# A change to a kernel

A Trainium2 kernel in raw Bass for eight cores. Each change is traced through the code before it is run; then its result is given, and at the end why.

## The inputs

From the reference program:

~~~python
D_MODEL = 1024
BATCH = 8
SEQ = 2048
DEPTH = 1
DEC_BATCH = 128
DEC_SEQ = 1
EXPAND = 2
D_MIX = EXPAND * D_MODEL
W_A = D_MIX // 2
W_B = D_MIX - W_A
CONV_WIDTH = 31
B_HEADS = 8
B_HEAD_DIM = W_B // B_HEADS
CHUNK = 128
D_IN = 3 * W_A + 3 * W_B
EPS = 1e-6
def setup_inputs(seed: int = 0) -> dict:
    key = jax.random.key(seed)
    ks = jax.random.split(key, 16)
    f32 = jnp.float32
    x_prompt = jax.random.normal(ks[0], (BATCH, SEQ, D_MODEL), f32)
    x_sample = jax.random.normal(ks[1], (DEC_BATCH, DEC_SEQ, D_MODEL), f32)
    state_conv = 0.5 * jax.random.normal(ks[2], (DEPTH, DEC_BATCH, CONV_WIDTH - 1, W_A), f32)
    norm_g = 1.0 + 0.01 * jax.random.normal(ks[3], (DEPTH, D_MODEL), f32)
    w_in = jax.random.normal(ks[4], (DEPTH, D_MODEL, D_IN), f32) * D_MODEL ** -0.5
    conv_w = jax.random.normal(ks[5], (DEPTH, CONV_WIDTH, W_A), f32) * CONV_WIDTH ** -0.5
    conv_b = 0.01 * jax.random.normal(ks[6], (DEPTH, W_A), f32)
    a_ln_g = 1.0 + 0.01 * jax.random.normal(ks[7], (DEPTH, W_A), f32)
    a_ln_b = 0.01 * jax.random.normal(ks[8], (DEPTH, W_A), f32)
    b_ln_g = 1.0 + 0.01 * jax.random.normal(ks[9], (DEPTH, W_B), f32)
    b_ln_b = 0.01 * jax.random.normal(ks[10], (DEPTH, W_B), f32)
    w_s = jax.random.normal(ks[11], (DEPTH, B_HEADS, CHUNK, CHUNK), f32) * CHUNK ** -0.5
    b_s = 1.0 + 0.01 * jax.random.normal(ks[12], (DEPTH, B_HEADS, CHUNK), f32)
    w_out = jax.random.normal(ks[13], (DEPTH, D_MIX, D_MODEL), f32) * (0.5 * D_MIX ** -0.5)
    final_g = 1.0 + 0.01 * jax.random.normal(ks[14], (D_MODEL,), f32)
    return {"x_prompt": x_prompt, "x_sample": x_sample, "state_conv": state_conv,
            "norm_g": norm_g, "w_in": w_in, "conv_w": conv_w, "conv_b": conv_b,
            "a_ln_g": a_ln_g, "a_ln_b": a_ln_b, "b_ln_g": b_ln_g, "b_ln_b": b_ln_b,
            "w_s": w_s, "b_s": b_s, "w_out": w_out, "final_g": final_g}
~~~

## The kernel

This version passes the check below. Parts that the changes do not touch are left out, as marked.

~~~python
import numpy as np
from contextlib import ExitStack
import concourse.bass as bass
import concourse.mybir as mybir
from concourse.bass_utils import run_bass_kernel_spmd
F32 = mybir.dt.float32
BF16 = mybir.dt.bfloat16
AF = mybir.ActivationFunctionType
ALU = mybir.AluOpType
AX = mybir.AxisListType
D = 1024
DIN = 6144
CW = 31
EPS = 1e-6
N_CORES = 8
SEQ = 2048
NS = 16
NTOK = SEQ + NS
PH = 16
# ... lines 20 to 22 left out
class Pairs:
    def __init__(self, tiles):
# ... lines 25 to 27 left out
        self.of = {}
    def take(self, eng, key, *release):
        i = self.n % len(self.tiles)
        self.n += 1
        for sem, value in self.held[i]:
            eng.wait_ge(sem, value)
        self.held[i] = [release[j:j + 2] for j in range(0, len(release), 2)]
        self.of[key] = self.tiles[i]
        return self.tiles[i]
V_PE = [0, 1, 2, 3, 4, 5, 6, 7, 8, 9, 16, 10, 15, 11, 12, 13, 14]
V_ORDER = [0, 1, 2, 3, 4, 5, 6, 7, 8, 9, 10, 15, 16, 11, 12, 13, 14]
O_PE = [0, 1, 2, 3, 4, 5, 6, 7, 16, 8, 9, 10, 11, 12, 13, 14, 15]
O_ORDER = [0, 1, 2, 3, 4, 5, 6, 7, 8, 9, 16, 10, 11, 12, 13, 14, 15]
# ... lines 41 to 47 stand in the diff
def bf16_of(tile):
    return tile[:].bitcast(BF16)
def tile_of(n):
    return n * 128, (128 if n < 16 else NS)
def build_program():
# ... lines 53 to 66 left out
    fgB_d = din("fgB", [128, D])
# ... lines 68 to 70 left out
    y_d = dout("y", [SEQ, D])
# ... lines 72 to 77 left out
    with es:
        base = 8320
        place = {"at": base}
        def at(name, off, shape, dt):
            return nc.alloc_sbuf_tensor_at("s_" + name, list(shape), dt, offset=off)
# ... lines 83 to 87 left out
        def new(name, shape, dt=F32):
            n = 4 if dt == F32 else 2
            for s in shape[1:]:
                n *= s
            return at(name, region(n), shape, dt)
        def sem(name):
            return es.enter_context(nc.semaphore(name))
        r_xt = base
        xT = new("xT", [128, 8, NTOK], BF16)
        r2 = region(34816)
        r3 = region(32768)
        mixA = new("mixA", [128, 8, NTOK], BF16)
        r5 = region(33024)
        ring = new("ring", [128, 4, 8, 256], BF16)
        tb = region(12288)
        rl = region(4096)
        Cm = new("Cm", [128, 8, 128])
        wsT = new("wsT", [128, 8, 128], BF16)
        aS = new("aS", [NS, D])
        ident = new("ident", [128, 128], BF16)
        ones = new("ones", [128, 128], BF16)
        vec = new("vec", [128, 56])
        M8 = new("M8", [128, 8])
        mhalf = new("mhalf", [128, 16])
        coef = new("coef", [128, 16])
        sel = new("sel", [128, 4, 16], BF16)
        vnT = new("vnT", [128, 8, NS])
        slS = new("slS", [128, 8, NS], BF16)
        yt = new("yt", [128, 2, 8, 128], BF16)
        smx = new("smx", [128, 51])
# ... lines 118 to 124 stand in the diff
        vhat = at("vhat", r2, [128, 16, D], BF16)
        wst = at("wst", r3, [128, 4, 2048], F32)
        st = at("st", r3, [120, 2, D], F32)
# ... lines 128 to 130 left out
        WO = at("WO", r3, [128, 16, D], BF16)
        T = at("T", r5, [128, 2, 8, 8, LAGS], BF16)
# ... lines 133 to 139 stand in the diff
        mixB = at("mixB", r5, [128, 8, NTOK], BF16)
        xh = at("xh", tb, [128, 4, D], BF16)
        junk = at("junk", tb + 8192, [128, D], BF16)
# ... lines 143 to 151 left out
        aS4 = at("aS4", r3 + 31744, [128, 256], F32)
        vhatS = at("vhatS", tb + 8192, [NS, D], BF16)
        tS = at("tS", rl, [NS, D], F32)
# ... lines 155 to 160 stand in the diff
        ng, alg, alb, blg, blb, ws00, bs0 = (vec[:, 8 * i:8 * i + 8] for i in range(7))
        xss, xms, xr = smx[:, 0:17], smx[:, 17:34], smx[:, 34:51]
        vbn = smv[:, 0:204].rearrange("p (t k) -> p t k", k=12)
        vmv = smv[:, 204:238].rearrange("p (t k) -> p t k", k=2)
        vr, vnb = smv[:, 238:255], smv[:, 255:272]
        lbn = sml[:, 0:192].rearrange("p (t k) -> p t k", k=12)
# ... lines 167 to 173 stand in the diff
        d_ws = sem("d_ws")
        d_bs = sem("d_bs")
        d_xf = [sem("d_xf%d" % i) for i in range(8)]
# ... lines 177 to 197 left out
        d_yo = [sem("d_yo%d" % i) for i in range(4)]
# ... lines 199 to 208 left out
        pe_yts = sem("pe_yts")
        pe_o = sem("pe_o")
        pe_oh = sem("pe_oh")
        act_ss = sem("act_ss")
        act_xt = sem("act_xt")
        act_sg = sem("act_sg")
# ... lines 215 to 218 left out
        act_gb = sem("act_gb")
        act_nrm = sem("act_nrm")
        act_ln = sem("act_ln")
# ... lines 222 to 227 stand in the diff
        dve_xt = sem("dve_xt")
        dve_wc = sem("dve_wc")
        dve_cm = sem("dve_cm")
# ... lines 231 to 244 left out
        dve_mb = sem("dve_mb")
# ... lines 246 to 251 left out
        dve_slf = sem("dve_slf")
        dve_os = sem("dve_os")
        dve_ya = sem("dve_ya")
# ... lines 255 to 260 stand in the diff
        pool_x = sem("pool_x")
        pool_cs = sem("pool_cs")
# ... lines 263 to 266 left out
        pool_y = sem("pool_y")
        block = es.enter_context(nc.Block())
        @block.tensor
        def _(pe):
            def warm(n, i=3):
                for _ in range(n):
                    pe.matmul(out=pairs.tiles[i][:, 512:1024], lhsT=ones[:], rhs=ones[:, 0:1].broadcast_to([128, 512]),
                              start=True, stop=True)
            def x_transposes(p):
                col, n, t0, nt = PARTS[p]
                if nt == 2:
                    bk = bf16_of(pairs.take(pe, ("xt", p, 0), act_xt, p + 1, dve_xt, p + 1))
                    halves = [bk[:, 0:1024], bk[:, 1024:2048]]
                else:
                    halves = [bf16_of(pairs.take(pe, ("xt", p, 0), act_xt, p + 1)),
                              bf16_of(pairs.take(pe, ("xt", p, 1), dve_xt, p + 1))]
                if p == 0:
                    pe.wait_ge(pool_c, 2)
                for i in range(nt):
                    t = t0 + i
                    pe.wait_ge(dve_xh, t + 1)
                    for k in range(8):
                        c = (k % 4) * n + i * 128
                        ins = pe.transpose(out=halves[k // 4][:, c:c + 128], in_=xh[:, t % 4, k * 128:(k + 1) * 128],
                                           identity=ident[:])
                    ins.then_inc(pe_xt, 1)
            def x_transposes_sample():
                bk = bf16_of(pairs.take(pe, "xts", act_xt, 7))
                pe.wait_ge(dve_xh, 17)
                for k in range(8):
                    ins = pe.transpose(out=bk[:, k * 16:k * 16 + NS], in_=xh[0:NS, 0, k * 128:(k + 1) * 128],
                                       identity=ident[0:NS, 0:NS])
                ins.then_inc(pe_xt, 1)
            def feature_major(bk, s, col, n):
                for j in range(2):
                    for k in range(8):
                        ins = pe.matmul(out=bk[:, j * 512:j * 512 + n], lhsT=ring[:, s, k, j * 128:(j + 1) * 128],
                                        rhs=xT[:, k, col:col + n], start=(k == 0), stop=(k == 7))
                return ins
            def gate(s, p):
                i = G_ORDER.index((s, p))
                bk = pairs.take(pe, ("g", s, p), act_sg, i + 1)
                if p == 0:
                    pe.wait_ge(dve_wc, s + 1)
                if s == 0:
                    pe.wait_ge(act_xt, p + 1)
                    if p < 6:
                        pe.wait_ge(dve_xt, p + 1)
                feature_major(bk, s, PARTS[p][0], PARTS[p][1]).then_inc(pe_g, 1)
            def row_sums():
# ... lines 317 to 319 left out
                for half in range(2):
                    ins = pe.matmul(out=bk[:, half * 512:(half + 1) * 512], lhsT=ones[:],
                                    rhs=wsT[:, 4 * half:4 * half + 4, :].rearrange("p h t -> p (h t)"),
                                    start=True, stop=True)
                ins.then_inc(pe_rs, 1)
            def conv_in(c2, u):
# ... lines 326 to 333 left out
                if u == 8:
                    for k in range(8):
                        w = ring[:, s:s + 2, k, :] if c2 else vW2[:, :, k, :]
                        for j in range(4):
                            ins = pe.matmul(out=bk[32 * j:32 * j + NS, 0:128], lhsT=xT[:, k, SEQ:NTOK],
# ... lines 339 to 341 left out
                for j in range(2):
                    for k in range(8):
                        w = ring[:, s:s + 2, k, :] if c2 else vW2[:, :, k, :]
                        ins = pe.matmul(out=bk[:, j * 512:(j + 1) * 512], lhsT=xT[:, k, 2 * u + j:SEQ:PH], rhs=w,
                                        start=(k == 0), stop=(k == 7))
                ins.then_inc(pe_a, 1)
            def conv(c2, q):
# ... lines 349 to 354 left out
                for g in range(8):
                    for d in range(3):
                        ins = pe.matmul(out=bk[:, g * 128:(g + 1) * 128],
# ... lines 358 to 361 left out
            def v_tile(n):
                t = V_PE[n]
                if t == 16:
                    bk = pairs.take(pe, ("v", t), act_raw, 1)
                    for k in range(8):
                        for j in range(4):
                            w = ring[:, 2 + j, k, :] if j < 2 else vW2[:, j - 2, k, :]
                            ins = pe.matmul(out=bk[32 * j:32 * j + NS, 0:256], lhsT=xT[:, k, SEQ:NTOK], rhs=w,
# ... lines 370 to 378 left out
                for half in range(2):
                    for k in range(8):
                        w = ring[:, 2:4, k, :] if half == 0 else vW2[:, :, k, :]
                        ins = pe.matmul(out=bk[0:P, half * 512:(half + 1) * 512], lhsT=xT[:, k, col:col + P], rhs=w,
                                        start=(k == 0), stop=(k == 7))
                ins.then_inc(pe_v, 1)
            def v_transposes_sample():
                bk = bf16_of(pairs.take(pe, "vt", dve_vt, 1))
                pe.wait_ge(act_vh, V_ORDER.index(16) + 1)
                for h in range(8):
                    ins = pe.transpose(out=bk[:, h * 16:h * 16 + NS], in_=vhatS[0:NS, h * 128:(h + 1) * 128],
                                       identity=ident[0:NS, 0:NS])
                ins.then_inc(pe_vt, 1)
# ... lines 392 to 398 left out
            def spatial(h, j):
# ... lines 400 to 402 left out
                for i in range(8):
                    ins = pe.matmul(out=bk[:, i * 128:(i + 1) * 128], lhsT=vhat[:, 8 * j + i, h * 128:(h + 1) * 128],
                                    rhs=wsT[:, h, :], start=True, stop=True, skip_group_check=True)
                ins.then_inc(pe_gt, 1)
            def sample_conv():
# ... lines 408 to 410 left out
                for half in range(2):
                    for g in range(4):
                        ins = pe.matmul(out=bk[0:NS, half * 512:(half + 1) * 512], lhsT=sel[0:120, g, :],
                                        rhs=prod[:, g, half * 512:(half + 1) * 512], start=(g == 0), stop=(g == 3))
                ins.then_inc(pe_sc, 1)
            def y_transposes_sample():
                bk = bf16_of(pairs.take(pe, "yts", dve_slf, 1))
                pe.wait_ge(dve_sl, 5)
                for c in range(8):
                    ins = pe.transpose(out=bk[:, c * 16:c * 16 + NS], in_=YS[0:NS, c * 128:(c + 1) * 128],
                                       identity=ident[0:NS, 0:NS])
                ins.then_inc(pe_yts, 1)
            def out_proj(n):
                t = O_PE[n]
                if t == 16:
                    bk = pairs.take(pe, ("o", t), dve_os, 1)
                    for k in range(16):
                        m = mixA if k < 8 else mixB
                        for j in range(4):
                            ins = pe.matmul(out=bk[32 * j:32 * j + NS, 0:256], lhsT=m[:, k % 8, SEQ:NTOK],
                                            rhs=WO[:, k, 256 * j:256 * j + 256], start=(k == 0), stop=(k == 15))
                    ins.then_inc(pe_o, 1)
                    return
                col, P = tile_of(t)
                bk = pairs.take(pe, ("o", t), dve_ya, O_ORDER.index(t) + 1)
# ... lines 436 to 439 left out
                for half in range(2):
                    for k in range(16):
                        if n == 0 and half == 0 and k % 2 == 0:
                            pe.wait_ge(d_wo[k // 2], 16)
                        if half == 0 and k == 8:
                            pe.wait_ge(dve_mb, 36 + t // 4)
# ... lines 446 to 454 stand in the diff
            warm(8)
            gate(0, 0)
            warm(10)
            x_transposes(1)
# ... lines 459 to 480 stand in the diff
            x_transposes(5)
            gate(2, 4)
# ... lines 483 to 503 left out
            for h in range(8):
                for b in range(4):
# ... lines 506 to 520 stand in the diff
                P = tile_of(t)[1]
                act.wait_ge(d_xf[t % 8], 16 * (t // 8 + 1))
                if t:
                    act.wait_ge(act_ss, t)
                act.activation(out=junk[0:P, :], in_=xf[0:P, t % 8, :], func=AF.Square,
                               accum_out=xss[0:P, t:t + 1]).then_inc(act_ss, 1)
            def x_out(p):
                col, n, t0, nt = PARTS[p]
                act.wait_ge(pe_xt, t0 + nt)
                if p == 0:
                    act.wait_ge(d_vec, 16)
                bk = bf16_of(pairs.of["xt", p, 0])
                for k in range(4):
                    ins = act.activation(out=xT[:, k, col:col + n], in_=bk[:, k * n:(k + 1) * n], func=AF.Copy,
                                         scale=ng[:, k:k + 1])
                ins.then_inc(act_xt, 1)
            def x_out_sample():
                act.wait_ge(pe_xt, 17)
                bk = bf16_of(pairs.of["xts"])
                for k in range(8):
                    ins = act.activation(out=xT[:, k, SEQ:NTOK], in_=bk[:, k * 16:k * 16 + NS], func=AF.Copy,
                                         scale=ng[:, k:k + 1])
                ins.then_inc(act_xt, 1)
            def gate(s, p):
                col, n = PARTS[p][0:2]
                act.wait_ge(pe_g, G_ORDER.index((s, p)) + 1)
                act.activation(out=mixA[:, 2 * s:2 * s + 2, col:col + n],
                               in_=pairs.of["g", s, p][:].rearrange("p (a b) -> p a b", a=2)[:, :, 0:n],
                               func=AF.Silu).then_inc(act_sg, 1)
            def tanh(c2, u):
# ... lines 551 to 555 left out
                if u < 8:
                    act.activation(out=th[:, n % 2, :, :], in_=bk[:].rearrange("p (a b) -> p a b", a=2)[:, :, 0:256],
                                   func=AF.Tanh, scale=0.5).then_inc(act_th, 1)
                else:
                    act.activation(out=th[:, n % 2, 0, 0:64], in_=bk[:, 0:64], func=AF.Tanh, scale=0.5).then_inc(act_th, 1)
            def last_rows(j):
                act.wait_ge(d_csp, 32 * (6 + j))
                act.activation(out=rowsf[96:128, :, :].rearrange("q p (g c) -> q g p c", c=8),
                               in_=X[96:128, 1, 16 * j:16 * j + 16, :].rearrange("q g (p c) -> q g p c", c=8),
                               func=AF.Copy, scale=0.5).then_inc(act_cs, 1)
            def v_raw(n):
                act.wait_ge(dve_bn, 2 * n + 2)
                act.activation(out=vraw[:], in_=pairs.of["v", 15][:], func=AF.Copy).then_inc(act_raw, 1)
            def v_raw_sample():
# ... lines 570 to 572 left out
                act.activation(out=vS4[:], in_=pairs.of["v", 16][:, 0:256], func=AF.Copy).then_inc(act_raw, 1)
            def v_norm(n):
                t = V_ORDER[n]
                P = tile_of(t)[1]
# ... lines 577 to 590 left out
                act.activation(out=out, in_=pairs.of["v", t][:] if t < 16 else vrawS[:], func=AF.Identity, scale=vr[0:P, t:t + 1],
                               bias=vnb[0:P, t:t + 1]).then_inc(act_vh, 1)
            def head_gate(h, b):
# ... lines 594 to 600 left out
                act.activation(out=sgb[:, n % 2, 0:cols], in_=pairs.of["b", h, b][:, 0:cols],
                               func=AF.Silu).then_inc(act_gb, 1)
            def conv_norm(f):
                if f == 8:
                    act.wait_ge(dve_ln, 2)
                act.activation(out=Y[:, :, f, :], in_=Y[:, :, f, :], func=AF.Identity, scale=lr[:, f:f + 1],
                               bias=lnb[:, f:f + 1]).then_inc(act_nrm, 1)
            def ln_silu(i):
# ... lines 609 to 614 left out
                act.activation(out=sl[:, i % 2, :].rearrange("p (b f) -> p b f", f=8),
                               in_=turned[i % 2][c].rearrange("p f b -> p b f"), func=AF.Silu, scale=alg[:, c:c + 1],
                               bias=alb[:, c:c + 1]).then_inc(act_ln, 1)
            def ln_silu_sample():
                act.wait_ge(dve_slf, 2)
                act.activation(out=slS[:], in_=slf[:], func=AF.Silu).then_inc(act_lns, 1)
            def y_square_last():
# ... lines 622 to 631 stand in the diff
                if n:
                    act.wait_ge(act_ys, n)
                act.activation(out=yjunk[0:P, :], in_=yb[0:P, n % 4, :], func=AF.Square,
                               accum_out=yss[0:P, n:n + 1]).then_inc(act_ys, 1)
            act.dma_start(out=vec[:], in_=vec_d).then_inc(d_vec, 16)
            act.wait_ge(pool_c, 3)
            act.activation(out=yss[:, 0:1], in_=mhalf[:, 0:1], func=AF.Silu)
            mean_square(0)
            mean_square(1)
            x_out(0)
            mean_square(2)
# ... lines 643 to 675 stand in the diff
            gate(0, 4)
            mean_square(16)
            gate(1, 4)
            x_out(5)
# ... lines 680 to 699 left out
            for h in range(8):
                for b in range(4):
# ... lines 702 to 705 left out
                    if h == 1 and b == 0:
                        conv_norm(14)
                        conv_norm(15)
# ... lines 709 to 715 stand in the diff
                    conv_norm(12)
                    conv_norm(13)
# ... lines 718 to 725 stand in the diff
                P = tile_of(t)[1]
                dve.wait_ge(act_ss, t + 1)
                dve.tensor_scalar(out=xms[0:P, t:t + 1], in0=xss[0:P, t:t + 1], scalar1=1.0 / D, scalar2=EPS,
                                  op0=ALU.mult, op1=ALU.add).then_inc(dve_ms, 1)
            def x_apply(t):
                P = tile_of(t)[1]
# ... lines 732 to 734 left out
                dve.tensor_scalar(out=xh[0:P, t % 4, :], in0=xf[0:P, t % 8, :], scalar1=xr[0:P, t:t + 1], scalar2=None,
                                  op0=ALU.mult).then_inc(dve_xh, 1)
            def weight_cast(s):
                dve.wait_ge(d_wst[s], 16)
                dve.tensor_copy(out=ring[:, s, :, :].rearrange("p k j -> p (k j)"),
                                in_=wst[:, s, :]).then_inc(dve_wc, 1)
            def x_out(p):
                col, n, t0, nt = PARTS[p]
                dve.wait_ge(pe_xt, t0 + nt)
                if p == 0:
                    dve.wait_ge(d_vec, 16)
                bk = bf16_of(pairs.of["xt", p, 0])[:, 1024:2048] if nt == 2 else bf16_of(pairs.of["xt", p, 1])
                for k in range(4):
                    ins = dve.tensor_scalar(out=xT[:, 4 + k, col:col + n], in0=bk[:, k * n:(k + 1) * n],
                                            scalar1=ng[:, 4 + k:5 + k], scalar2=None, op0=ALU.mult)
                ins.then_inc(dve_xt, 1)
            def conv_in(c2, u):
# ... lines 752 to 761 left out
                if u == 8:
                    dve.scalar_tensor_tensor(out=aS4[:, 64 * c2:64 * (c2 + 1)], in0=th[:, n % 2, 0, 0:64], scalar=1.0,
                                             in1=bk[:, 64:128], op0=ALU.add, op1=ALU.mult).then_inc(dve_x, 1)
                    return
                for j in range(2):
                    p = 2 * u + j
                    dve.scalar_tensor_tensor(out=X[:, c2 % 2, :, p * 8:(p + 1) * 8],
                                             in0=th[:, n % 2, j, :].rearrange("p (g c) -> p g c", c=8), scalar=1.0,
                                             in1=bk[:, j * 512 + 256:(j + 1) * 512].rearrange("p (g c) -> p g c", c=8),
                                             op0=ALU.add, op1=ALU.mult).then_inc(dve_x, 1)
            def conv_matrix(i):
# ... lines 773 to 778 left out
                for c in range(8):
                    ins = dve.tensor_scalar(out=T[:, i % 2, :, c, :],
                                            in0=Wl[:, c2 % 2, q * n:(q + 1) * n].rearrange("p (g l) -> p g l", l=LAGS),
                                            scalar1=M8[:, c:c + 1], scalar2=None, op0=ALU.mult)
                ins.then_inc(dve_t, 1)
            def conv_out(i):
# ... lines 785 to 794 left out
                dve.tensor_tensor(out=Y[:, c // 128, :, j:j + 64].rearrange("p f (g c) -> p g f c", c=8),
                                  in0=pairs.of["cv", i][:].rearrange("p (g c f) -> p g f c", f=PH, c=8),
                                  in1=cbB[:, c:c + 64].rearrange("p (g c) -> p g c", c=8).unsqueeze(2)
                                  .broadcast_to([128, 8, PH, 8]), op=ALU.add).then_inc(dve_y, 1)
            def v_stats(n):
                t = V_ORDER[n]
                P = tile_of(t)[1]
# ... lines 802 to 829 left out
            def conv_norm_scale():
# ... lines 831 to 834 left out
                dve.tensor_scalar(out=lmv[:, :, 1], in0=lmv[:, :, 1], scalar1=EPS, scalar2=None,
                                  op0=ALU.add).then_inc(dve_ln, 1)
            def conv_norm_shift():
                dve.wait_ge(pool_l, 1)
                dve.scalar_tensor_tensor(out=lnb[:], in0=lmv[:, :, 0], scalar=-1.0, in1=lr[:], op0=ALU.mult,
                                         op1=ALU.mult).then_inc(dve_ln, 1)
                dve.wait_ge(dve_ln, 2)
            def conv_norm(f):
                dve.tensor_scalar(out=Y[:, :, f, :], in0=Y[:, :, f, :], scalar1=lr[:, f:f + 1], scalar2=lnb[:, f:f + 1],
                                  op0=ALU.mult, op1=ALU.add).then_inc(dve_nrm, 1)
            def head_u(h, b):
                n = h * 5 + b
                dve.wait_ge(act_gb, n + 1)
                if n >= 2:
                    dve.wait_ge(dve_mb, n - 1)
# ... lines 850 to 852 left out
                dve.tensor_tensor(out=ug[:, n % 2, 0:cols], in0=pairs.of["b", h, b][:, 512:512 + cols],
                                  in1=sgb[:, n % 2, 0:cols], op=ALU.mult).then_inc(dve_ug, 1)
            def spatial(h, b):
# ... lines 856 to 860 left out
                if i >= 2:
                    dve.wait_ge(dve_mb, (i - 2) // 4 * 5 + (i - 2) % 4 + 1)
                gk = pairs.of["gt", h, b // 2]
                dve.scalar_tensor_tensor(
# ... lines 865 to 867 left out
                    op0=ALU.mult, op1=ALU.add).then_inc(dve_tm, 1)
            def head_mix(h, b):
                n, i = h * 5 + b, h * 4 + b
                dve.wait_ge(dve_ug, n + 1)
                if b < 4:
                    dve.wait_ge(dve_tm, i + 1)
                    dve.tensor_tensor(out=mixB[:, h, 512 * b:512 * (b + 1)], in0=tm[:, i % 2, :], in1=ug[:, n % 2, :],
                                      op=ALU.mult).then_inc(dve_mb, 1)
                else:
                    if h == 0:
                        dve.wait_ge(dve_vt, 2)
                    dve.tensor_tensor(out=mixB[:, h, SEQ:NTOK], in0=vnT[:, h, :], in1=ug[:, n % 2, 0:NS],
                                      op=ALU.mult).then_inc(dve_mb, 1)
            def sample_products(g):
# ... lines 882 to 884 left out
                dve.tensor_tensor(out=prod[:, g, :], in0=st[:, g % 2, :], in1=cw30[:], op=ALU.mult).then_inc(dve_pr, 1)
            def sample_taps():
# ... lines 887 to 889 left out
                dve.tensor_tensor(out=tS[:], in0=pairs.of["sc"][0:NS, :], in1=cbB[0:NS, :], op=ALU.add).then_inc(dve_sc, 1)
            def sample_last_tap():
                dve.wait_ge(d_w30, 16)
                dve.wait_ge(d_as, 64)
                dve.tensor_tensor(out=w30B[:], in0=w30B[:], in1=aS[:], op=ALU.mult).then_inc(dve_lt, 1)
                dve.wait_ge(dve_lt, 1)
                dve.tensor_tensor(out=w30B[:], in0=w30B[:], in1=tS[:], op=ALU.add).then_inc(dve_lt, 1)
            def sample_norm_scale():
                dve.wait_ge(dve_lt, 2)
                for half in range(2):
                    dve.bn_stats(out=sms[0:NS, 6 * half:6 * half + 6],
                                 in_=w30B[:, half * 512:(half + 1) * 512]).then_inc(dve_sl, 1)
# ... lines 902 to 904 left out
                dve.tensor_scalar(out=sms[0:NS, 13:14], in0=sms[0:NS, 13:14], scalar1=EPS, scalar2=None,
                                  op0=ALU.add).then_inc(dve_sl, 1)
            def sample_norm():
# ... lines 908 to 913 stand in the diff
                    i = 2 * c + half
                    dve.wait_ge(act_ln, i + 1)
                    dve.tensor_tensor(out=m[:, :, 8 * half:8 * half + 8],
                                      in0=sl[:, half, :].rearrange("p (b f) -> p b f", f=8),
                                      in1=m[:, :, 8 * half:8 * half + 8], op=ALU.mult).then_inc(dve_ma, 1)
            def y_add(n):
                P = tile_of(O_ORDER[n])[1]
                t = O_ORDER[n]
                if t < 16:
                    dve.wait_ge(pe_o, O_PE.index(t) + 1)
# ... lines 924 to 926 left out
                dve.tensor_tensor(out=yb[0:P, n % 4, :], in0=pairs.of["o", t][:] if t < 16 else oS[:],
                                  in1=yb[0:P, n % 4, :], op=ALU.add).then_inc(dve_ya, 1)
            def y_sample_out():
                dve.wait_ge(pe_o, O_PE.index(16) + 1)
                dve.tensor_copy(out=oS4[:], in_=pairs.of["o", 16][:, 0:256]).then_inc(dve_os, 1)
            def y_last():
                bk = pairs.of["o", 15]
                dve.wait_ge(pe_oh, 1)
# ... lines 935 to 954 stand in the diff
                dve.tensor_scalar(out=yms[0:P, n:n + 1], in0=yss[0:P, n:n + 1], scalar1=1.0 / D, scalar2=EPS,
                                  op0=ALU.mult, op1=ALU.add).then_inc(dve_ym, 1)
            def y_apply(n):
                P = tile_of(O_ORDER[n])[1]
                dve.wait_ge(pool_y, n + 1)
                if n == 0:
                    dve.wait_ge(d_fg, 16)
                dve.scalar_tensor_tensor(out=yb[0:P, n % 4, :], in0=yb[0:P, n % 4, :], scalar=yr[0:P, n:n + 1],
                                         in1=fgB[0:P, :], op0=ALU.mult, op1=ALU.mult).then_inc(dve_yf, 1)
            for t in range(2):
                x_scale(t)
                x_apply(t)
            weight_cast(0)
            x_out(0)
            for t in (2, 3):
                x_scale(t)
# ... lines 971 to 982 stand in the diff
            x_out(3)
            dve.wait_ge(pool_c, 2)
            dve.tensor_reduce(out=M8[:], in_=ident[:].rearrange("p (j c) -> p c j", c=8), axis=AX.X,
                              op=ALU.add).then_inc(dve_c, 1)
            dve.wait_ge(dve_c, 1)
            dve.tensor_scalar(out=M8[:], in0=M8[:], scalar1=0.5, scalar2=None, op0=ALU.mult).then_inc(dve_c, 1)
            dve.tensor_tensor(out=coef[:, 0:8], in0=ws00, in1=blg, op=ALU.mult).then_inc(dve_c, 1)
            dve.tensor_tensor(out=coef[:, 8:16], in0=ws00, in1=blb, op=ALU.mult).then_inc(dve_c, 1)
# ... lines 991 to 998 stand in the diff
            x_apply(16)
            for g in range(4):
# ... lines 1001 to 1005 left out
            for h in range(8):
                dve.scalar_tensor_tensor(out=Cm[:, h, :], in0=pairs.of["rs"][:, h * 128:(h + 1) * 128],
                                         scalar=blb[:, h:h + 1], in1=Cm[:, h, :], op0=ALU.mult,
                                         op1=ALU.add).then_inc(dve_cm, 1)
# ... lines 1010 to 1021 left out
            dve.tensor_scalar(out=aS4[:], in0=aS4[:], scalar1=0.5, scalar2=None, op0=ALU.mult).then_inc(dve_as, 1)
# ... lines 1023 to 1033 left out
            for h in range(8):
                for b in range(4):
# ... lines 1036 to 1053 left out
                        conv_norm(7)
                        sample_last_tap()
                    if h == 2 and b == 1:
# ... lines 1057 to 1075 stand in the diff
            for n in range(16):
                if O_ORDER[n] == 8:
                    y_sample_out()
# ... lines 1079 to 1083 left out
        def _(pool):
# ... lines 1085 to 1097 left out
            def last_rows(c2, j):
# ... lines 1099 to 1106 left out
                pool.tensor_scalar(out=rowsf[96:128, :, :].rearrange("q p (g c) -> q g p c", c=8),
                                   in0=X[96:128, c2 % 2, 16 * j:16 * j + 16, :].rearrange("q g (p c) -> q g p c", c=8),
                                   scalar1=0.5, scalar2=None, op0=ALU.mult).then_inc(pool_cs, 1)
# ... lines 1110 to 1128 left out
            for t in range(17):
                P = tile_of(t)[1]
# ... lines 1131 to 1141 left out
            pool.wait_ge(pe_g, G_ORDER.index((1, 6)) + 1)
            load_slot(6, 0)
            load_slot(7, 1)
            pool.wait_ge(pe_g, G_ORDER.index((3, 6)) + 1)
# ... lines 1146 to 1164 left out
            for n in range(17):
                t = V_ORDER[n]
                P = tile_of(t)[1]
# ... lines 1168 to 1191 left out
            for n in range(17):
                P = tile_of(O_ORDER[n])[1]
# ... lines 1194 to 1196 left out
        def _(sp):
            def load_x(t):
                P = tile_of(t)[1]
# ... lines 1200 to 1203 left out
            def load_gate(s):
                sp.dma_start(out=wst[:, s, :], in_=win_d[s]).then_inc(d_wst[s], 16)
# ... lines 1206 to 1237 left out
            def load_y(n):
                t = O_ORDER[n]
                col, P = tile_of(t)
                if n >= 4:
                    sp.wait_ge(d_yo[n % 4], 16 * (n // 4))
                sp.dma_start(out=yb[0:P, n % 4, :], in_=x_d[col:col + P, :] if t < 16 else xs_d).then_inc(d_yb[n % 4], 16)
            def store_y(n):
                t = O_ORDER[n]
                col, P = tile_of(t)
                sp.wait_ge(dve_yf, n + 1)
                sp.dma_start(out=y_d[col:col + P, :] if t < 16 else ys_d, in_=yb[0:P, n % 4, :]).then_inc(d_yo[n % 4], 16)
            load_x(0)
            load_x(1)
            load_gate(0)
# ... lines 1252 to 1260 stand in the diff
            for t in range(8, 17):
                load_x(t)
            sp.dma_start(out=wsf[:].rearrange("p h t -> p (h t)"), in_=wsT_d).then_inc(d_ws, 16)
# ... lines 1264 to 1301 left out
            sp.dma_start(out=fgB[:], in_=fgB_d).then_inc(d_fg, 16)
            for n in range(16):
# ... lines 1304 to 1306 left out
                        sp.dma_start(out=oS[:, 256 * j:256 * j + 256], in_=oS4[32 * j:32 * j + NS, :]).then_inc(d_os, 16)
                store_y(n)
# ... lines 1309 to 1315 stand in the diff
            sp.wait_ge(d_css, 16)
            sp.wait_ge(d_shift, 16)
# ... lines 1318 to 1320 left out
def _host_layout(inp):
# ... lines 1322 to 1324 left out
    def rows(v, n):
        return np.ascontiguousarray(np.broadcast_to(np.asarray(v, f).reshape(1, 1024), (n, 1024)))
# ... lines 1327 to 1342 left out
    vec = np.concatenate([pc(inp[k][0]) for k in ("norm_g", "a_ln_g", "a_ln_b", "b_ln_g", "b_ln_b")]
                         + [np.broadcast_to(ws[:, 0, 0].reshape(1, 8), (128, 8)),
                            np.broadcast_to(bs[:, 0].reshape(1, 8), (128, 8))], 1)
# ... lines 1346 to 1384 left out
~~~

## The check

Each version is built for the chip and then run in the instruction-level simulator with its race detector on. The run must end, and the outputs must be finite and agree with the reference within bounds. A version can fail by a data race, a semaphore race, a deadlock, NaN or inf, wrong values, a read of memory that it has not written, or a refusal by the build. The simulator fills memory that was never written with NaN and refuses most reads of bytes that still belong to an earlier tile.

## Change 1, to the kernel above

~~~diff
--- before.py
+++ after.py
@@ -41,7 +41,7 @@
 CHUNKS = {(1, 3): 0, (2, 2): 1, (3, 0): 2, (3, 3): 3, (4, 2): 4, (5, 0): 5, (5, 3): 6, (6, 2): 7}
 PARTS = [(0, 256, 0, 2), (256, 256, 2, 2), (512, 256, 4, 2), (768, 256, 6, 2), (1024, 512, 8, 4), (1536, 512, 12, 4),
          (SEQ, NS, 16, 1)]
-G_ORDER = [(0, 0), (1, 0), (0, 1), (1, 1), (2, 0), (2, 1), (3, 0), (3, 1), (0, 2), (1, 2), (2, 2), (3, 2), (0, 3), (1, 3),
+G_ORDER = [(0, 0), (1, 0), (0, 1), (1, 1), (2, 0), (0, 2), (1, 2), (2, 1), (2, 2), (3, 0), (3, 1), (3, 2), (0, 3), (1, 3),
            (2, 3), (3, 3), (0, 4), (1, 4), (2, 4), (3, 4), (0, 5), (1, 5), (0, 6), (1, 6), (2, 5), (3, 5), (2, 6), (3, 6)]
 def x_count(c2, u):
     return c2 * 17 + min(2 * u + 2, 17)
@@ -118,7 +118,7 @@
         smv = new("smv", [128, 17 * 12 + 17 * 2 + 34])
         sml = new("sml", [128, 16 * 12 + 16 * 2 + 32])
         sms = new("sms", [128, 16])
-        smy = new("smy", [128, 53])
+        smy = new("smy", [128, 54])
         xf = at("xf", r2, [128, 8, D], F32)
         X = at("X", r2, [128, 2, NG, 128], BF16)
         XT = at("XT", r2 + 16384, [128, 2, NG, NBK + 16], BF16)
@@ -133,7 +133,7 @@
         Wl = at("Wl", r5 + 12288, [128, 2, NG * LAGS], BF16)
         vW2 = at("vW2", r5 + 18432, [128, 2, 8, 256], BF16)
         cbB = at("cbB", r5 + 26720, [128, D], F32)
-        slf = at("slf", r5 + 24768, [128, 8, NS], F32)
+        slf = at("slf", r5 + 28896, [128, 8, NS], F32)
         yt2 = at("yt2", r5 + 28896, [128, 2, 8, 128], BF16)
         w30B = at("w30B", r5 + 22624, [NS, D], F32)
         YS = at("YS", r5 + 26720, [NS, D], BF16)
@@ -155,6 +155,7 @@
         sl = at("sl", rl, [128, 2, D], BF16)
         yb = at("yb", r_xt, [128, 4, D], F32)
         fgB = at("fgB", r_xt + 16384, [128, D], F32)
+        ylz = at("ylz", r_xt + 27648, [128, D], F32)
         yjunk = at("yjunk", r_xt + 20480, [128, D], BF16)
         oS4 = at("oS4", r_xt + 22528, [128, 256], F32)
         oS = at("oS", r_xt + 23552, [NS, D], F32)
@@ -167,7 +168,7 @@
         lmv = sml[:, 192:224].rearrange("p (t k) -> p t k", k=2)
         lr, lnb = sml[:, 224:240], sml[:, 240:256]
         yss, yms, yr = smy[:, 0:17], smy[:, 17:34], smy[:, 34:51]
-        ylast, yhalf = smy[:, 51:52], smy[:, 52:53]
+        ylast, yhalf = smy[:, 51:53], smy[:, 53:54]
         turned = [[yt[:, j], yt2[:, j]] + [Y[:, c, 8 * j:8 * j + 8, :] for c in range(6)] for j in range(2)]
         pairs = Pairs([es.enter_context(nc.psum_tensor("pp%d" % i, [128, 1024], F32)) for i in range(4)])
         d_vec = sem("d_vec")
@@ -222,6 +223,7 @@
         act_lns = sem("act_lns")
         act_ys = sem("act_ys")
         act_yh = sem("act_yh")
+        act_yf = sem("act_yf")
         dve_c = sem("dve_c")
         dve_ms = sem("dve_ms")
         dve_xh = sem("dve_xh")
@@ -255,6 +257,7 @@
         dve_yh = sem("dve_yh")
         dve_ym = sem("dve_ym")
         dve_yf = sem("dve_yf")
+        dve_yz = sem("dve_yz")
         pool_c = sem("pool_c")
         pool_ws = sem("pool_ws")
         pool_z = sem("pool_z")
@@ -446,9 +449,17 @@
                         m = mixA if k < 8 else mixB
                         ins = pe.matmul(out=bk[0:P, half * 512:(half + 1) * 512], lhsT=m[:, k % 8, col:col + P],
                                         rhs=WO[:, k, half * 512:(half + 1) * 512], start=(k == 0), stop=(k == 15))
-                    if n == 16 and half == 0:
-                        ins.then_inc(pe_oh, 1)
                 ins.then_inc(pe_o, 1)
+            def out_proj_last():
+                bk = pairs.take(pe, ("o", 15), dve_ya, 17)
+                bk2 = pairs.take(pe, ("o", "last"), dve_ya, 17)
+                pe.wait_ge(dve_mb, 39)
+                for c, n, out in ((0, 512, bk[:, 0:512]), (512, 256, bk[:, 512:768]), (768, 256, bk2[:, 0:256])):
+                    for k in range(16):
+                        m = mixA if k < 8 else mixB
+                        ins = pe.matmul(out=out, lhsT=m[:, k % 8, 1920:2048], rhs=WO[:, k, c:c + n],
+                                        start=(k == 0), stop=(k == 15))
+                    ins.then_inc(pe_oh if c < 768 else pe_o, 1)
             pe.wait_ge(pool_c, 3)
             warm(28)
             x_transposes(0)
@@ -459,22 +470,22 @@
             gate(1, 0)
             gate(0, 1)
             gate(1, 1)
+            x_transposes(2)
+            pe.wait_ge(act_sg, 2)
+            warm(3)
             gate(2, 0)
-            gate(2, 1)
-            pe.wait_ge(act_sg, 5)
-            warm(4, 2)
-            x_transposes(2)
-            warm(3, 2)
-            gate(3, 0)
-            gate(3, 1)
             gate(0, 2)
             gate(1, 2)
+            gate(2, 1)
+            gate(2, 2)
+            gate(3, 0)
             x_transposes(3)
-            gate(2, 2)
+            gate(3, 1)
             gate(3, 2)
-            for s in range(3):
-                gate(s, 3)
+            gate(0, 3)
+            gate(1, 3)
             x_transposes(4)
+            gate(2, 3)
             gate(3, 3)
             gate(0, 4)
             gate(1, 4)
@@ -506,15 +517,16 @@
                     if b % 2 == 0 and h:
                         spatial(h, b // 2)
                     head_in(h, b)
+                    if b == 0 and h == 5:
+                        y_transposes_sample()
                     if b == 0 and h == 0:
                         spatial(0, 0)
                     if b == 2 and h == 0:
                         spatial(0, 1)
                 head_in(h, 4)
-                if h == 4:
-                    y_transposes_sample()
-            for n in range(17):
+            for n in range(16):
                 out_proj(n)
+            out_proj_last()
         @block.scalar
         def _(act):
             def mean_square(t):
@@ -622,10 +634,17 @@
                 act.wait_ge(dve_yh, 1)
                 act.wait_ge(act_ys, 16)
                 act.activation(out=yjunk[:, 0:512], in_=yb[:, 0, 0:512], func=AF.Square,
-                               accum_out=ylast[:]).then_inc(act_yh, 1)
+                               accum_out=ylast[:, 0:1]).then_inc(act_yh, 1)
+                act.wait_ge(dve_yh, 3)
+                act.activation(out=yjunk[:, 512:768], in_=yb[:, 0, 512:768], func=AF.Square,
+                               accum_out=ylast[:, 1:2]).then_inc(act_yh, 1)
                 act.wait_ge(dve_ya, 17)
-                act.activation(out=yjunk[:, 512:1024], in_=yb[:, 0, 512:1024], func=AF.Square,
+                act.activation(out=yjunk[:, 768:1024], in_=yb[:, 0, 768:1024], func=AF.Square,
                                accum_out=yss[:, 16:17]).then_inc(act_ys, 1)
+            def y_apply_last():
+                act.wait_ge(dve_yz, 1)
+                act.wait_ge(pool_y, 17)
+                act.activation(out=ylz[:, 512:1024], in_=ylz[:, 512:1024], func=AF.Copy, scale=yr[:, 16:17]).then_inc(act_yf, 1)
             def y_square(n):
                 P = tile_of(O_ORDER[n])[1]
                 act.wait_ge(dve_ya, n + 1)
@@ -643,33 +662,33 @@
             mean_square(3)
             gate(0, 0)
             x_out(1)
+            mean_square(4)
+            mean_square(5)
             gate(1, 0)
             gate(0, 1)
-            mean_square(4)
             gate(1, 1)
-            mean_square(5)
+            x_out(2)
             gate(2, 0)
+            gate(0, 2)
+            mean_square(6)
+            gate(1, 2)
+            mean_square(7)
             gate(2, 1)
-            x_out(2)
-            mean_square(6)
+            mean_square(8)
+            gate(2, 2)
+            mean_square(9)
             gate(3, 0)
-            mean_square(7)
+            mean_square(10)
+            x_out(3)
             gate(3, 1)
-            gate(0, 2)
-            mean_square(8)
-            gate(1, 2)
-            x_out(3)
-            mean_square(9)
-            gate(2, 2)
-            mean_square(10)
+            mean_square(11)
             gate(3, 2)
-            mean_square(11)
+            mean_square(12)
             gate(0, 3)
-            mean_square(12)
+            mean_square(13)
             gate(1, 3)
-            mean_square(13)
+            x_out(4)
             gate(2, 3)
-            x_out(4)
             mean_square(14)
             gate(3, 3)
             mean_square(15)
@@ -709,7 +728,7 @@
                     if (h, b) in CHUNKS:
                         ln_silu(2 * CHUNKS[h, b])
                         ln_silu(2 * CHUNKS[h, b] + 1)
-                    if h == 5 and b == 2:
+                    if h == 6 and b == 0:
                         ln_silu_sample()
                 head_gate(h, 4)
                 if h == 0:
@@ -718,8 +737,9 @@
             for n in range(16):
                 y_square(n)
             y_square_last()
-            act.wait_ge(dve_yf, 18)
-            act.dma_start(out=y_d[1920:2048, 512:1024], in_=yb[:, 0, 512:1024]).then_inc(d_yo[0], 16)
+            y_apply_last()
+            act.wait_ge(act_yf, 1)
+            act.dma_start(out=y_d[1920:2048, 512:1024], in_=ylz[:, 512:1024]).then_inc(d_yo[0], 16)
         @block.vector
         def _(dve):
             def x_scale(t):
@@ -908,6 +928,14 @@
                 dve.wait_ge(pool_s, 1)
                 dve.tensor_scalar(out=YS[:], in0=w30B[:], scalar1=sms[0:NS, 12:13], scalar2=sms[0:NS, 14:15],
                                   op0=ALU.subtract, op1=ALU.mult).then_inc(dve_sl, 1)
+            def sample_affine():
+                dve.wait_ge(pe_yts, 1)
+                bk = bf16_of(pairs.of["yts"])
+                dve.tensor_tensor(out=slf[:], in0=bk[:, 0:128].rearrange("p (c s) -> p c s", s=NS),
+                                  in1=alg.unsqueeze(2).broadcast_to([128, 8, NS]), op=ALU.mult).then_inc(dve_slf, 1)
+                dve.wait_ge(dve_slf, 1)
+                dve.tensor_tensor(out=slf[:], in0=slf[:], in1=alb.unsqueeze(2).broadcast_to([128, 8, NS]),
+                                  op=ALU.add).then_inc(dve_slf, 1)
             def mix_a(c):
                 m = mixA[:, c, 0:SEQ].rearrange("p (b f) -> p b f", f=PH)
                 for half in range(2):
@@ -935,20 +963,33 @@
                 dve.wait_ge(d_yb[0], 80)
                 dve.tensor_tensor(out=yb[:, 0, 0:512], in0=bk[:, 0:512], in1=yb[:, 0, 0:512],
                                   op=ALU.add).then_inc(dve_yh, 1)
+                dve.wait_ge(dve_yh, 1)
+                dve.tensor_tensor(out=ylz[:, 0:512], in0=yb[:, 0, 0:512], in1=fgB[:, 0:512], op=ALU.mult)
                 dve.wait_ge(act_yh, 1)
-                dve.tensor_scalar(out=yhalf[:], in0=ylast[:], scalar1=1.0 / D, scalar2=EPS, op0=ALU.mult,
+                dve.tensor_scalar(out=yhalf, in0=ylast[:, 0:1], scalar1=1.0 / D, scalar2=EPS, op0=ALU.mult,
                                   op1=ALU.add).then_inc(dve_yh, 1)
+                dve.wait_ge(pe_oh, 2)
+                dve.tensor_tensor(out=yb[:, 0, 512:768], in0=bk[:, 512:768], in1=yb[:, 0, 512:768],
+                                  op=ALU.add).then_inc(dve_yh, 1)
+                dve.wait_ge(dve_yh, 3)
+                dve.tensor_tensor(out=ylz[:, 512:768], in0=yb[:, 0, 512:768], in1=fgB[:, 512:768], op=ALU.mult)
                 dve.wait_ge(pe_o, 17)
-                dve.tensor_tensor(out=yb[:, 0, 512:1024], in0=bk[:, 512:1024], in1=yb[:, 0, 512:1024],
+                dve.tensor_tensor(out=yb[:, 0, 768:1024], in0=pairs.of["o", "last"][:, 0:256], in1=yb[:, 0, 768:1024],
                                   op=ALU.add).then_inc(dve_ya, 1)
+                dve.wait_ge(act_yh, 2)
+                dve.scalar_tensor_tensor(out=yhalf, in0=ylast[:, 1:2], scalar=1.0 / D, in1=yhalf, op0=ALU.mult,
+                                         op1=ALU.add).then_inc(dve_yh, 1)
+                dve.wait_ge(dve_ya, 17)
+                dve.tensor_tensor(out=ylz[:, 768:1024], in0=yb[:, 0, 768:1024], in1=fgB[:, 768:1024],
+                                  op=ALU.mult).then_inc(dve_yz, 1)
                 dve.wait_ge(act_ys, 17)
-                dve.wait_ge(dve_yh, 2)
-                dve.scalar_tensor_tensor(out=yms[:, 16:17], in0=yss[:, 16:17], scalar=1.0 / D, in1=yhalf[:], op0=ALU.mult,
+                dve.wait_ge(dve_yh, 4)
+                dve.scalar_tensor_tensor(out=yms[:, 16:17], in0=yss[:, 16:17], scalar=1.0 / D, in1=yhalf, op0=ALU.mult,
                                          op1=ALU.add).then_inc(dve_ym, 1)
                 dve.wait_ge(pool_y, 17)
-                for c in (0, 512):
-                    dve.scalar_tensor_tensor(out=yb[:, 0, c:c + 512], in0=yb[:, 0, c:c + 512], scalar=yr[:, 16:17],
-                                             in1=fgB[:, c:c + 512], op0=ALU.mult, op1=ALU.mult).then_inc(dve_yf, 1)
+                dve.wait_ge(dve_yz, 1)
+                dve.tensor_scalar(out=ylz[:, 0:512], in0=ylz[:, 0:512], scalar1=yr[:, 16:17], scalar2=None,
+                                  op0=ALU.mult).then_inc(dve_yf, 1)
             def y_scale(n):
                 P = tile_of(O_ORDER[n])[1]
                 dve.wait_ge(act_ys, n + 1)
@@ -971,12 +1012,12 @@
                 x_apply(t)
             weight_cast(1)
             x_out(1)
-            weight_cast(2)
             for t in (4, 5):
                 x_scale(t)
                 x_apply(t)
+            weight_cast(2)
+            x_out(2)
             weight_cast(3)
-            x_out(2)
             for t in (6, 7):
                 x_scale(t)
                 x_apply(t)
@@ -991,8 +1032,11 @@
             dve.wait_ge(dve_c, 4)
             dve.tensor_tensor(out=coef[:, 8:16], in0=coef[:, 8:16], in1=bs0, op=ALU.add).then_inc(dve_c, 1)
             for p in (4, 5):
-                for t in range(4 * p - 8, 4 * p - 4):
-                    x_scale(t)
+                t0 = 4 * p - 8
+                x_scale(t0)
+                for t in range(t0, t0 + 4):
+                    if t < t0 + 3:
+                        x_scale(t + 1)
                     x_apply(t)
                 x_out(p)
             x_scale(16)
@@ -1057,19 +1101,13 @@
                         sample_norm_scale()
                     if h == 3 and b == 1:
                         sample_norm()
+                    if h == 5 and b == 1:
+                        sample_affine()
                     if (h, b) in CHUNKS:
                         mix_a(CHUNKS[h, b])
                 head_u(h, 4)
                 head_mix(h, 4)
-                if h == 4:
-                    dve.wait_ge(pe_yts, 1)
-                    bk = bf16_of(pairs.of["yts"])
-                    dve.tensor_tensor(out=slf[:], in0=bk[:, 0:128].rearrange("p (c s) -> p c s", s=NS),
-                                      in1=alg.unsqueeze(2).broadcast_to([128, 8, NS]), op=ALU.mult).then_inc(dve_slf, 1)
-                    dve.wait_ge(dve_slf, 1)
-                    dve.tensor_tensor(out=slf[:], in0=slf[:], in1=alb.unsqueeze(2).broadcast_to([128, 8, NS]),
-                                      op=ALU.add).then_inc(dve_slf, 1)
-                if h == 5:
+                if h == 6:
                     dve.wait_ge(act_lns, 1)
                     dve.tensor_tensor(out=mixA[:, :, SEQ:NTOK], in0=slS[:], in1=mixA[:, :, SEQ:NTOK],
                                       op=ALU.mult).then_inc(dve_mas, 1)
@@ -1252,9 +1290,9 @@
             load_x(2)
             load_x(3)
             load_gate(1)
-            load_gate(2)
             load_x(4)
             load_x(5)
+            load_gate(2)
             load_gate(3)
             load_x(6)
             load_x(7)
@@ -1309,7 +1347,7 @@
                 if n + 3 < 17:
                     load_y(n + 3)
             sp.wait_ge(dve_yf, 17)
-            sp.dma_start(out=y_d[1920:2048, 0:512], in_=yb[:, 0, 0:512]).then_inc(d_yo[0], 16)
+            sp.dma_start(out=y_d[1920:2048, 0:512], in_=ylz[:, 0:512]).then_inc(d_yo[0], 16)
             for i in range(4):
                 sp.wait_ge(d_yo[i], 96 if i == 0 else 64)
             sp.wait_ge(d_csp, 256)
~~~

### Trace

1. Hunks in order.
- `G_ORDER`: positions 5 to 11 are permuted.
- `smy` grows from 53 to 54 columns. `slf` moves to `r5 + 28896`. New `ylz` at `r_xt + 27648`. `ylast` gets two columns, `yhalf` column 53. New semaphores `act_yf`, `dve_yz`.
- PE: `out_proj_last` replaces the 17th `out_proj`. The gate/transpose order and the warm-up change. `y_transposes_sample` moves to h=5, b=0.
- ACT: three squares for the last tile, `y_apply_last`, a new early order, `ln_silu_sample` at (6,0), and the final DMA from `ylz`.
- DVE: `sample_affine` at (5,1), a rewritten `y_last`, a new early order, interleaved `x_scale`, and the mixA sample product at h=6.
- SP: gate 2 is loaded after x4 and x5. The final store reads `ylz`.

2. Gate order. PE issues g00, xt1, g10, g01, g11, xt2, g20, g02, g12, g21, g22, g30, xt3, g31, g32, g03, g13, xt4, g23, g33. Without the transposes this equals the new `G_ORDER` entry by entry. ACT's gates run in the same sequence, so `G_ORDER.index + 1` matches both `pe_g` and `act_sg`. Every (0,p) still precedes the other gates of its p, so the `act_xt`/`dve_xt` waits under `if s == 0` cover the xT reads of (2,1), (2,2) and (3,1).

3. Does `warm(3)`, which writes `pairs.tiles[3][:, 512:1024]`, hit a live bank? Takes: xt0 slot 0, g00 slot 1, xt1 slot 2, g10 slot 3, g01 slot 0, g11 slot 1, xt2 slot 2. Tile 3 belongs to g10, index 1 in `G_ORDER`. `pe.wait_ge(act_sg, 2)` stands before the warm-up, so ACT has read it. g20 then takes slot 3 on the same engine.

4. Deadlock in the early part. DVE: apply 4 and 5, cast 2, `x_out(2)`, cast 3, apply 6 and 7. `x_out(2)` needs xt2, which precedes g20 on PE. g20 needs cast 2, which precedes `x_out(2)`. ACT runs squares 4 and 5 before `gate(1, 0)`; they need only loads. ACT's `x_out(2)` follows gate(1,1), and PE's g02 needs it with no return edge.
- Middle: g22 takes slot 3 (g20, `act_sg` 5), g30 slot 0 (g02, 6), xt3 slot 1 (g12, 7), g31 slot 2 (g21, 8). ACT reaches all of these after squares 6 to 9. xt3 needs squares 6 and 7, which follow gates (0,2) and (1,2), both earlier on PE.
- Last: xt4 takes slots 2 and 3, held by g31 and g32. It needs applies 8 to 11, hence squares to 11, placed after gate(3,1). No cycle appears. The exact waits inside `load_x` and `x_apply` are left out.

5. The interleaved `x_scale`: for p=4 the order is scale 8, scale 9, apply 8, scale 10, apply 9, scale 11, apply 10, apply 11. The scale order stays ascending, so `dve_ms` counts hold. For p=5, scale 15 needs square 15, after gate(3,3), which needs only xt4 and earlier. The order closes. SP still issues every x and gate load on its own semaphore.

6. `slf` bytes. It occupies 512 bytes, r5+28896 to 29408. `mixB` head h starts at 4128h, so head 7 starts exactly at 28896. `yt2` and the end of `cbB` (26720 to 30816) also cover it. Can `slf` destroy `yt2`? `yt2` is chunk 1, read by ACT at (2,2); DVE's `mix_a(1)` waits `act_ln` there, long before (5,1). `cbB` serves the convolution and `sample_taps`, and `yt2` already had to follow it. Can head 7 destroy `slf`? ACT reads it at (6,0), and DVE executes `dve.wait_ge(act_lns, 1)` after `head_mix(6, 4)`, before any head 7 write. The old place would lie under head 6, so the move is consistent.

7. `YS` occupies 26720 to 28768, in head 6. PE now reads it at (5,0). `sample_affine` waits `pe_yts` at (5,1), before head 6 is written.

8. Slots around the moved transpose: gt(5,0)=s, b0=s+1, yts=s+2, b1=s+3, gt(5,1)=s, b2=s+1, b3=s+2. b3 waits `dve_slf` 1, which DVE gives in (5,1), needing only blocks 0 and 1. The total number of takes is unchanged, so later slots keep their residues. ACT's `ln_silu_sample` needs `dve_slf` 2 from (5,1); DVE needs `act_lns` only after head 6. No cycle.

9. `out_proj_last`. `O_PE[16]` is 15, so `range(16)` omits exactly that tile. Its first take waits for tile 11's release (`dve_ya` 13), the second for tile 12's (14). Both come before `y_last`. `dve_mb` 39 equals 36 + 15//4. Outputs are banks of 512, 256 and 256 fp32 in three different banks; the Trainium skill's PSUM page bounds one matmul output by one 2 KiB bank and warns against sharing a bank between engines. DVE reads each bank only after its own increment: `pe_oh` 1, `pe_oh` 2, `pe_o` 17.

10. `ylz` bytes: r_xt+27648 to 31744, after `oS` (23552 to 27648) and inside xT's 33024. xT was last read by PE before the output projection. The left-out placements are not judged.

11. `y_last` counters. `dve_yh`: add =1, yhalf =2, second add =3, yhalf update =4. ACT waits 1, then 3; `act_yh` is 1, 2. The yhalf update needs the old yhalf, covered by the wait for 3. `dve_ya` 17 drives the last square, `act_ys` 17 feeds yms, and `pool_y` 17 gives yr. The sum of three squares over D plus EPS is complete. No wait is circular.

12. The first two `ylz` writes carry no increment. Are ACT's reads of 512:768 ordered? `dve_yz` is posted by a later DVE instruction, after waits on still later increments. The Trainium skill describes the VectorE queue as strict FIFO, with the next op held until the pipeline empties, though it says DRAIN alone does not make a same-engine read safe. Here a semaphore from a later, completed DVE op stands between: `dve_yz` 1 for ACT, and for DVE's own read of 0:512.

13. `y_apply_last` scales 512:1024 on ACT; DVE scales 0:512. The bytes are disjoint. Copy with a pointer scale is already the form used in `x_out`. `act_yf` 1 precedes the DMA. `dve_yf` reaches 16 + 1 = 17 for SP. `d_yo[0]` gets 64 + 32 = 96.

14. Space: `smy` goes from 212 to 216 bytes. The printed regions and base come to about 226,500 bytes of 229,376, so four bytes leave ample room.

15. Weighing: no fault was found. The riskiest access is `slf` under `yt2` and head 7 of `mixB`, closed by `dve.wait_ge(act_lns, 1)` at h=6; next is ACT's read of `ylz`, closed by `dve_yz`. The forecast is a pass, with residual risk in the left-out waits.

Verdict before the run: it passes the check (chance of passing: 84 in 100).

### Result

The version passed the check. It also gave the right result on a Trainium2 chip.

## Why change 1 passed

A near version failed with a data race:

~~~text
RaceCondition: Single-core race (core 0)
WRITE(s_mixB_82) without proper synchronization with prior op READ(s_slf_78) which is Activation instruction #190, but this WRITE is only synchronized with Activation instructions through #189.
Prior Instruction I-4195 : ACT Activation out=[dt.bfloat16@s_slS_57_set:[[128, 128], [1, 128]]] in=[dt.float32@s_slf_78_set:[[128, 128], [1, 128]], 0, 1, 0] func=ActivationFunctionType.Silu  update:S[act_lns]++1
Current Instruction I-5245 : DVE TensorTensor out=[dt.bfloat16@s_mixB_82_set+12384:[[16512, 128], [1, 512]]] in=[dt.float32@s_tm_92_set:[[1024, 128], [1, 512]], dt.float32@s_ug_91_set:[[1024, 128], [1, 512]]] op=AluOpType.mult  update:S[dve_mb]++1
~~~

From that version to this one:

~~~diff
--- before.py
+++ after.py
@@ -134,5 +134,5 @@
         vW2 = at("vW2", r5 + 18432, [128, 2, 8, 256], BF16)
         cbB = at("cbB", r5 + 26720, [128, D], F32)
-        slf = at("slf", r5 + 24768, [128, 8, NS], F32)
+        slf = at("slf", r5 + 28896, [128, 8, NS], F32)
         yt2 = at("yt2", r5 + 28896, [128, 2, 8, 128], BF16)
         w30B = at("w30B", r5 + 22624, [NS, D], F32)
@@ -453,9 +453,10 @@
             def out_proj_last():
                 bk = pairs.take(pe, ("o", 15), dve_ya, 17)
+                bk2 = pairs.take(pe, ("o", "last"), dve_ya, 17)
                 pe.wait_ge(dve_mb, 39)
-                for c, n in ((0, 512), (512, 256), (768, 256)):
+                for c, n, out in ((0, 512, bk[:, 0:512]), (512, 256, bk[:, 512:768]), (768, 256, bk2[:, 0:256])):
                     for k in range(16):
                         m = mixA if k < 8 else mixB
-                        ins = pe.matmul(out=bk[:, c:c + n], lhsT=m[:, k % 8, 1920:2048], rhs=WO[:, k, c:c + n],
+                        ins = pe.matmul(out=out, lhsT=m[:, k % 8, 1920:2048], rhs=WO[:, k, c:c + n],
                                         start=(k == 0), stop=(k == 15))
                     ins.then_inc(pe_oh if c < 768 else pe_o, 1)
@@ -974,5 +975,5 @@
                 dve.tensor_tensor(out=ylz[:, 512:768], in0=yb[:, 0, 512:768], in1=fgB[:, 512:768], op=ALU.mult)
                 dve.wait_ge(pe_o, 17)
-                dve.tensor_tensor(out=yb[:, 0, 768:1024], in0=bk[:, 768:1024], in1=yb[:, 0, 768:1024],
+                dve.tensor_tensor(out=yb[:, 0, 768:1024], in0=pairs.of["o", "last"][:, 0:256], in1=yb[:, 0, 768:1024],
                                   op=ALU.add).then_inc(dve_ya, 1)
                 dve.wait_ge(act_yh, 2)
~~~

The easiest place to break is the new home of `slf`, because `mixB` shares the r5 region. Head h of `mixB` starts at byte 4128h: head 6 at 24768, head 7 at 28896. ACT reads `slf` in `ln_silu_sample`, placed at `h == 6 and b == 0`. DVE waits for that read with `dve.wait_ge(act_lns, 1)`, which stands under `if h == 6` after `head_mix(h, 4)`. That wait therefore guards head 7 and comes too late for head 6. With `slf` at `r5 + 28896`, its 512 bytes lie, among the heads, only under head 7, so the wait closes the reuse.

The near version kept `r5 + 24768`. The message names a DVE multiply writing `s_mixB_82_set+12384`, 512 columns wide. Element 12384 is 6 × 2064, byte 24768: `head_mix(6, 0)`. It conflicts with the Silu read of `slf`, Activation instruction #190, while the write was ordered only through #189.

The deciding rule comes from the code's layout and the message: a write over bytes that another engine still reads needs a wait that covers that read, on its own increment or on something that follows its completion. What the near version does on a chip is not run.

The trace in hindsight. The forecast was right. Step 6 placed `slf` under head 7, found `act_lns` before that head's writes, and saw that "The old place would lie under head 6", which the near version's message bears out.

Step 1 is false in a detail: "positions 5 to 11 are permuted". Position 11 holds `(3, 2)` in both lists, so only 5 to 10 move. Nothing rests on it. Step 4 is false in a detail too: "ACT reaches all of these after squares 6 to 9". In ACT's new order gates (2,0) and (0,2), which give `act_sg` 5 and 6, stand before square 6, and gate (2,1), which gives 8, follows only squares 6 and 7. Step 5's "on its own semaphore" does not hold for the x loads: `d_xf` has eight semaphores, and tiles 0, 8 and 16 share `d_xf[0]`, told apart by the count `16 * (t // 8 + 1)`. Neither changes the verdict.

The slot walks of steps 3, 4 and 8, the releases 13 and 14 in step 9, and the total in step 14 (226,468 bytes before any padding) recount correctly. Steps 4 and 10 leave left-out waits and placements open; the pass settles those for the simulator only, and the chip run gave the right result.

To carry over. When a read of a scratch buffer is moved later in a head loop, compute which head's output slice covers the buffer's bytes. Check that the wait on the read precedes the first write of that slice, not only of the next one.
